# A change to a kernel

A Trainium2 kernel in Tile for eight cores. Each change is traced through the code before it is run; then its result is given, and at the end why.

## The inputs

From the reference program:

~~~python
D_MODEL = 1024
BATCH = 1
SEQ = 512
DEPTH = 2
CHUNK = 64
N_MIXERS = 2
EPS = 1e-6
SSD_EXPAND = 2
SSD_D_INNER = SSD_EXPAND * D_MODEL
SSD_HEAD_DIM = 64
SSD_N_HEADS = SSD_D_INNER // SSD_HEAD_DIM
SSD_N_GROUPS = 8
SSD_HEADS_PER_GROUP = SSD_N_HEADS // SSD_N_GROUPS
SSD_D_STATE = 128
SSD_CONV_W = 4
SSD_BC_DIM = SSD_N_GROUPS * SSD_D_STATE
SSD_CONV_DIM = SSD_D_INNER + 2 * SSD_BC_DIM
SSD_IN_DIM = SSD_D_INNER + SSD_CONV_DIM + SSD_N_HEADS
SC_WIDTH = D_MODEL
SC_CONV_W = 3
FFN_HIDDEN = 2816
FFN_CONV_W = 3
N_SSD_LAYERS = (DEPTH + 1) // 2
N_SC_LAYERS = DEPTH // 2
kernel_name = "hybrid_ssd_shortconv_convffn_sandwich"
_drawn_inputs = setup_float32
def setup_float32(seed: int = 0) -> dict:
    key = jax.random.key(0)
    ks = jax.random.split(key, 20)
    f32 = jnp.float32
    nrm = lambda k, shape, s: jax.random.normal(k, shape, f32) * s
    x = jax.random.normal(ks[0], (BATCH, SEQ, D_MODEL), f32)
    gains = lambda k: 1.0 + nrm(k, (DEPTH, D_MODEL), 0.02)
    dt0 = jnp.exp(jax.random.uniform(ks[8], (N_SSD_LAYERS, SSD_N_HEADS), f32,
                                     np.float32(np.log(1e-3)), np.float32(np.log(1e-1))))
    return {
        "x": x,
        "mix_pre_g": gains(ks[1]),
        "mix_post_g": gains(ks[2]),
        "ffn_pre_g": gains(ks[3]),
        "ffn_post_g": gains(ks[4]),
        "ssd_w_in": nrm(ks[5], (N_SSD_LAYERS, D_MODEL, SSD_IN_DIM), D_MODEL ** -0.5),
        "ssd_conv_w": nrm(ks[6], (N_SSD_LAYERS, SSD_CONV_W, SSD_CONV_DIM), SSD_CONV_W ** -0.5),
        "ssd_conv_b": nrm(ks[7], (N_SSD_LAYERS, SSD_CONV_DIM), 0.01),
        "ssd_dt_bias": dt0 + jnp.log(-jnp.expm1(-dt0)),
        "ssd_A_log": jnp.log(jax.random.uniform(ks[9], (N_SSD_LAYERS, SSD_N_HEADS), f32, 1.0, 16.0)),
        "ssd_D": 1.0 + nrm(ks[10], (N_SSD_LAYERS, SSD_N_HEADS), 0.1),
        "ssd_norm_w": 1.0 + nrm(ks[11], (N_SSD_LAYERS, SSD_D_INNER), 0.02),
        "ssd_w_out": nrm(ks[12], (N_SSD_LAYERS, SSD_D_INNER, D_MODEL), SSD_D_INNER ** -0.5),
        "sc_w_in": nrm(ks[13], (N_SC_LAYERS, D_MODEL, 3 * SC_WIDTH), D_MODEL ** -0.5),
        "sc_conv_w": nrm(ks[14], (N_SC_LAYERS, SC_CONV_W, SC_WIDTH), SC_CONV_W ** -0.5),
        "sc_w_out": nrm(ks[15], (N_SC_LAYERS, SC_WIDTH, D_MODEL), SC_WIDTH ** -0.5),
        "ffn_w_up": nrm(ks[16], (DEPTH, D_MODEL, 2 * FFN_HIDDEN), D_MODEL ** -0.5),
        "ffn_conv_w": nrm(ks[17], (DEPTH, FFN_CONV_W, FFN_HIDDEN), FFN_CONV_W ** -0.5),
        "ffn_conv_b": nrm(ks[18], (DEPTH, FFN_HIDDEN), 0.01),
        "ffn_w_down": nrm(ks[19], (DEPTH, FFN_HIDDEN, D_MODEL), FFN_HIDDEN ** -0.5),
    }
def setup_float32(seed=0):
    import zlib
    import numpy as np
    out = dict(_drawn_inputs(seed))
    spreads = {}
    factors = {'ffn_post_g': 3.155, 'ssd_conv_b': 3.454, 'ffn_conv_b': 6.286}
    for name, (base, spread) in spreads.items():
        noise = np.random.default_rng([zlib.crc32(name.encode()), seed]).standard_normal(out[name].shape)
        drawn = base * np.exp(spread * noise) if base else spread * noise
        out[name] = __import__('jax').numpy.asarray(drawn.astype(out[name].dtype))
    for name, factor in factors.items():
        out[name] = (out[name] * factor).astype(out[name].dtype)
    return out
def setup_inputs():
    return {k: jnp.asarray(v).astype(jnp.bfloat16) for k, v in setup_float32(0).items()}
~~~

## The kernel

This version passes the check below.

~~~python
import concourse.bass as bass
from concourse import mybir
from concourse.masks import make_identity
A = mybir.AluOpType
F = mybir.ActivationFunctionType
BF = mybir.dt.bfloat16
F32 = mybir.dt.float32
ALL = ("core_a", "core_b", "hbm")
RG = [list(range(8))]
EPS = 1e-6
NJ = 4
T = 128
D = 1024
def input_shard_spec():
    return {
        "ssd_w_out": (None, ALL, None),
        "ffn_w_down": (None, ALL, None),
        "sc_w_out": (None, ALL, None),
        "ssd_norm_w": (None, ALL),
        "sc_conv_w": (None, None, ALL),
        "ffn_conv_w": (None, None, ALL),
        "ffn_conv_b": (None, ALL),
        "ssd_dt_bias": (None, ALL),
        "ssd_A_log": (None, ALL),
        "ssd_D": (None, ALL),
    }
def kernel(tc, ins, outs):
    from contextlib import ExitStack
    with ExitStack() as ctx:
        _Kernel(tc, ins, outs, ctx).build()
class _Kernel:
    def __init__(self, tc, ins, outs, ctx):
        self.tc, self.nc, self.ins, self.out = tc, tc.nc, ins, outs[0]
        self.ctx = ctx
        pool = lambda name, bufs, **k: ctx.enter_context(tc.tile_pool(name=name, bufs=bufs, **k))
        self.const = pool("const", 1)
        self.work = pool("work", 2)
        self.small = pool("small", 2)
        self.ps = pool("ps", 2, space=bass.MemoryType.PSUM)
        self.ps1 = pool("ps1", 1, space=bass.MemoryType.PSUM)
    def c(self, name, shape, dt=BF):
        return self.const.tile(shape, dt, name=name)
    def w(self, tag, shape, dt=BF):
        return self.work.tile(shape, dt, name=tag, tag=tag)
    def s(self, tag, shape, dt=F32):
        return self.small.tile(shape, dt, name=tag, tag=tag)
    def p(self, tag, shape, dt=F32):
        return (self.ps if tag in ("u2", "dn") else self.ps1).tile(shape, dt, name="ps_" + tag, tag=tag)
    def constants(self):
        nc = self.nc
        self.ident = self.c("ident", [128, 128])
        make_identity(nc, self.ident[:])
        self.ident4 = self.c("ident4", [4, 4], F32)
        nc.vector.tensor_copy(self.ident4[:], self.ident[0:4, 0:4])
        self.tri = self.c("tri", [128, 128])
        nc.gpsimd.memset(self.tri[:], 1.0)
        nc.gpsimd.affine_select(out=self.tri[:], in_=self.tri[:], compare_op=A.is_ge, fill=0.0, base=0,
                                pattern=[[1, 128]], channel_multiplier=-1)
        self.ones = self.c("ones", [128, 128])
        nc.gpsimd.memset(self.ones[:], 1.0)
        self.epst = self.c("epst", [128, 1], F32)
        nc.vector.memset(self.epst[:], EPS)
        self.sel = self.c("sel", [128, 16])
        with nc.allow_low_precision("0/1 selection matrix, exact"):
            nc.vector.tensor_reduce(out=self.sel[:], in_=self.ident[:].rearrange("p (s t) -> p t s", s=8),
                                    axis=mybir.AxisListType.X, op=A.add)
        self.eps2 = self.c("eps2", [128, 1], F32)
        nc.vector.memset(self.eps2[:], EPS * EPS)
        self.sele = self.c("sele", [128, 16])
        nc.vector.tensor_scalar(self.sele[:], self.sel[:], EPS * D / 2048, None, A.mult)
        self.mask4 = self.c("mask4", [128, 4, 128])
        for h in range(4):
            nc.vector.tensor_scalar(self.mask4[:, h, :], self.tri[:], 30000.0, -30000.0, A.mult, A.add)
    def loads(self):
        nc, ins = self.nc, self.ins
        pid = nc.sync.partition_id()
        def ld(out, in_):
            return nc.sync.dma_start(out=out, in_=in_)
        later = self.later = []
        cw, cb = ins["ssd_conv_w"], ins["ssd_conv_b"]
        x = ins["x"]
        self.xo = self.c("xo", [64, D])
        xs = x[0].rearrange("(j t) d -> j t d", j=NJ)[:, bass.ds(pid * 16, 16), :]
        ld(self.xo[:], xs)
        self.pr0 = self.c("pr0", [2, D])
        ld(self.pr0[:], ins["mix_pre_g"][:, :])
        wi = ins["ssd_w_in"][0].rearrange("(k p) c -> p k c", p=128)
        self.wx = self.c("wx", [128, 8, 256])
        self.wb = self.c("wb", [128, 8, 128])
        self.wc = self.c("wc", [128, 8, 128])
        self.wz = self.c("wz", [128, 8, 256])
        self.wdt = self.c("wdt", [128, 8, 4])
        ld(self.wx[:], wi[:, :, bass.ds(pid * 256 + 2048, 256)])
        ld(self.wb[:], wi[:, :, bass.ds(pid * 128 + 4096, 128)])
        ld(self.wdt[:], wi[:, :, bass.ds(pid * 4 + 6144, 4)])
        ld(self.wc[:], wi[:, :, bass.ds(pid * 128 + 5120, 128)])
        self.hp = self.c("hp", [128, 3, 4])
        self.prow = self.c("prow", [32, D])
        prow = self.prow
        nc.vector.memset(prow[:], 0.0)
        self.brow = self.c("brow", [128, 512])
        nc.vector.memset(self.brow[:], 0.0)
        ld(self.hp[:, 0, :], ins["ssd_dt_bias"][0:1, :].to_broadcast([128, 4]))
        ld(self.hp[:, 1, :], ins["ssd_A_log"][0:1, :].to_broadcast([128, 4]))
        ld(self.brow[0:1, 0:256], cb[:, bass.ds(pid * 256, 256)])
        ld(self.brow[0:1, 256:384], cb[:, bass.ds(pid * 128 + 2048, 128)])
        ld(self.brow[0:1, 384:512], cb[:, bass.ds(pid * 128 + 3072, 128)])
        ld(self.hp[:, 2, :], ins["ssd_D"][0:1, :].to_broadcast([128, 4]))
        pa = nc.gpsimd.partition_id()
        la = lambda out, in_: nc.gpsimd.dma_start(out=out, in_=in_)
        la(prow[8:12, 0:256], cw[0, :, bass.ds(pa * 256, 256)])
        la(prow[8:12, 256:384], cw[0, :, bass.ds(pa * 128 + 2048, 128)])
        la(prow[8:12, 384:512], cw[0, :, bass.ds(pa * 128 + 3072, 128)])
        def add(out, in_):
            later.append(lambda: ld(out, in_))
        for k in (0, 4):
            add(self.wz[:, k:k + 4, :], wi[:, k:k + 4, bass.ds(pid * 256, 256)])
        add(prow[13:14, 0:256], ins["ssd_norm_w"][0:1, :])
        for i, n in enumerate(("mix_pre_g", "mix_post_g", "ffn_pre_g", "ffn_post_g")):
            add(prow[2 * i:2 * i + 2, :], ins[n][:, :])
        add(prow[14:17, 0:128], ins["sc_conv_w"][0, :, :])
        add(prow[17:23, 0:352], ins["ffn_conv_w"][:, :, :].rearrange("l t i -> (l t) i"))
        add(prow[23:25, 0:352], ins["ffn_conv_b"][:, :])
        self.wo = self.c("wo", [128, 2, D])
        for b in range(2):
            add(self.wo[:, b, :], ins["ssd_w_out"][0, b * 128:b * 128 + 128, :])
        self.wg, self.wv, self.wd = [], [], []
        self.wsc = self.c("wsc", [128, 8, 3, 128])
        self.wso = self.c("wso", [128, D])
        for l in range(2):
            up = ins["ffn_w_up"][l].rearrange("(k p) c -> p k c", p=128)
            dn = ins["ffn_w_down"][l]
            g = self.c(f"wg{l}", [128, 8, 384])
            v = self.c(f"wv{l}", [128, 8, 384])
            d = self.c(f"wd{l}", [128, 3, D])
            nc.gpsimd.memset(g[:, :, 352:384], 0.0)
            nc.gpsimd.memset(v[:, :, 352:384], 0.0)
            for t, o in ((g, 0), (v, 2816)):
                for k in range(0, 8, 2):
                    add(t[:, k:k + 2, 0:352], up[:, k:k + 2, bass.ds(pid * 352 + o, 352)])
            for b, n in enumerate((128, 128, 96)):
                add(d[0:n, b, :], dn[b * 128:b * 128 + n, :])
            self.wg.append(g)
            self.wv.append(v)
            self.wd.append(d)
            if l == 0:
                ws = ins["sc_w_in"][0].rearrange("(k p) c -> p k c", p=128)
                for i in range(3):
                    for k in (0, 4):
                        add(self.wsc[:, k:k + 4, i, :], ws[:, k:k + 4, bass.ds(pid * 128 + i * 1024, 128)])
                add(self.wso[:], ins["sc_w_out"][0])
    def fetch(self, n, after=True):
        for _ in range(n):
            if self.later:
                i = self.later.pop(0)()
                if after:
                    self.tc.add_manual_dep(
                        i.ins, self.mark.ins.name,
                        mybir.DependencyInfo(mybir.DependencyClass.Sync, mybir.DependencyReason.DATA),
                        reason="pace the weight loads")
    def own_tokens(self):
        nc = self.nc
        px = self.p("u1", [128, 8, 64], BF)
        for k in range(8):
            nc.tensor.transpose(px[:, k, :], self.xo[:, k * 128:(k + 1) * 128], self.ident[0:64, 0:64])
        sq = self.w("sgs", [128, 8, 64])
        nc.scalar.activation(sq[:], px[:], F.Square)
        ss = self.p("ch", [128, 64])[:]
        for k in range(8):
            nc.tensor.matmul(ss, self.ones[:], sq[:, k, :], start=k == 0, stop=k == 7)
        pg = self.p("u2", [128, 8, 2], BF)
        for k in range(8):
            nc.tensor.transpose(pg[:, k, :], self.pr0[:, k * 128:(k + 1) * 128], self.ident[0:2, 0:2])
        g0 = self.c("g0", [128, 8], F32)
        nc.vector.tensor_copy(g0[:], pg[:, :, 0])
        xg = self.w("sgl", [128, 8, 64], F32)
        nc.vector.tensor_tensor(xg[:], px[:], g0[:].unsqueeze(2).to_broadcast([128, 8, 64]), A.mult)
        r = self.rstd(ss, D, [128, 64], "r0")
        for j in range(NJ):
            ob = self.s(f"ob0{j}", [128, 8, 16], BF)
            t = slice(16 * j, 16 * j + 16)
            self.mark = nc.vector.tensor_tensor(ob[:], xg[:, :, t], r[:, t].unsqueeze(1).to_broadcast([128, 8, 16]), A.mult)
            self.gather(0, j, ob)
        self.res = []
        for j in range(NJ):
            q = self.c(f"res{j}", [128, 8, 16], F32)
            nc.vector.tensor_copy(q[:], px[:, :, 16 * j:16 * j + 16])
            self.res.append(q)
    def warm(self, n):
        scr = self.p("cv", [128, 512])
        for _ in range(n):
            self.nc.tensor.matmul(scr[:], self.ident[:], self.mask4[:].rearrange("p h l -> p (h l)"), start=True, stop=True)
    def conv_params(self):
        nc = self.nc
        pt = self.p("u2", [128, 4, 32], BF)
        for k in range(4):
            nc.tensor.transpose(pt[:, k, :], self.prow[:, k * 128:(k + 1) * 128], self.ident[0:32, 0:32])
        self.cwt = self.c("cwt", [128, 4, 4], F32)
        nc.vector.tensor_copy(self.cwt[:], pt[:, :, 8:12])
        self.dg = self.c("dg", [128, 16, 128])
        for b in range(4):
            for t in range(4):
                nc.vector.tensor_scalar(self.dg[:, 4 * b + t, :], self.ident[:], self.cwt[:, b, t:t + 1], None, A.mult)
    def params(self):
        nc = self.nc
        pt = self.p("u2", [128, 8, 32], BF)
        for k in range(8):
            nc.tensor.transpose(pt[:, k, :], self.prow[:, k * 128:(k + 1) * 128], self.ident[0:32, 0:32])
        self.prm = self.c("prm", [128, 8, 32], F32)
        nc.vector.tensor_copy(self.prm[:], pt[:])
        prm = self.prm
        self.g_post = [prm[:, :, 2], prm[:, :, 6], prm[:, :, 3], prm[:, :, 7]]
        self.g_next = [prm[:, :, 4], prm[:, :, 1], prm[:, :, 5], None]
        self.dch = self.c("dch", [128, 2], F32)
        hd = self.hp[:, 2, :].rearrange("p (b e) -> p e b", e=2)
        for e in range(2):
            nc.vector.tensor_copy(self.dch[64 * e:64 * e + 64, :], hd[64 * e:64 * e + 64, e, :])
        self.dgd = self.c("dgd", [128, 2, 128])
        for b in range(2):
            nc.vector.tensor_scalar(self.dgd[:, b, :], self.ident[:], self.dch[:, b:b + 1], None, A.mult)
        for b in range(2):
            nc.vector.tensor_scalar(self.wo[:, b, :], self.wo[:, b, :], prm[:, b, 13:14], None, A.mult)
    def rstd(self, ss, n, shape, tag, eps=None):
        nc = self.nc
        l = self.s(tag + "l", shape)
        nc.scalar.activation(l[:], ss, F.Ln, bias=(eps or self.epst)[:], scale=1.0 / n)
        r = self.s(tag + "r", shape)
        nc.scalar.activation(r[:], l[:], F.Exp, scale=-0.5)
        return r
    def gather(self, s, j, ob):
        cc, hr = self.cc, self.hr[s, j]
        sem = cc.sems[16 + s * NJ + j]
        inc = cc.remote_dma_broadcast_einops(hr[:], ob[:].rearrange("p k t -> p (k t)"), remote_sem=sem,
                                             repeat="R p f -> S p R f")
        cc.wait_inc(sem, inc, acquire=[hr[:]])
        hv = hr[:].rearrange("p r (k t) -> p r k t", k=8)
        self.h[s, j] = lambda k: hv[:, :, k, :]
    def dt_all(self):
        nc = self.nc
        nega = self.c("nega", [128, 4], F32)
        nc.scalar.activation(nega[:], self.hp[:, 1, :], F.Exp)
        nc.vector.tensor_scalar(nega[:], nega[:], -1.0, None, A.mult)
        pd = self.p("sm", [128, 3, 16])
        pdt = self.p("dn", [4, 512])
        for j in range(NJ):
            self.in_proj(pdt[:, j * T:(j + 1) * T], lambda k: self.wdt[:, k, :], self.h[0, j])
        dtt = self.c("dtt", [4, 512], F32)
        nc.scalar.copy(dtt[:], pdt[:])
        yield
        for j in range(NJ):
            nc.tensor.transpose(pd[:, 0, 4 * j:4 * j + 4], dtt[:, j * T:(j + 1) * T], self.ident4[:])
        b44 = lambda v: v.unsqueeze(1).to_broadcast([128, 4, 4])
        sh = [128, 4, 4]
        v = self.c("dtv", sh, F32)
        nc.vector.tensor_tensor(v[:], pd[:, 0, :].rearrange("p (j h) -> p j h", j=4), b44(self.hp[:, 0, :]), A.add)
        e = self.c("dte", sh, F32)
        nc.scalar.activation(e[:], v[:], F.Abs)
        nc.scalar.activation(e[:], e[:], F.Exp, scale=-1.0)
        nc.scalar.activation(e[:], e[:], F.Ln, bias=1.0)
        self.dt = self.c("dt", sh, F32)
        nc.vector.scalar_tensor_tensor(self.dt[:], v[:], 0.0, e[:], A.max, A.add)
        a = self.c("dta", sh, F32)
        nc.vector.tensor_tensor(a[:], self.dt[:], b44(nega[:]), A.mult)
        ab = self.c("dtab", [128, 2, 16])
        self.ab = ab
        af = a[:].rearrange("p j h -> p (j h)")
        nc.vector.tensor_copy(ab[:, 0, :], af)
        nc.vector.tensor_tensor(ab[:, 1, :], af, ab[:, 0, :], A.subtract)
        yield
        for i in range(2):
            nc.tensor.matmul(pd[:, 1, :], self.tri[:], ab[:, i, :], start=i == 0, stop=i == 1)
        for i in range(2):
            nc.tensor.matmul(pd[:, 2, :], self.ones[:], ab[:, i, :], start=i == 0, stop=i == 1)
        self.nacs = self.c("nacs", [128, 16], F32)
        nc.vector.tensor_scalar(self.nacs[:], pd[:, 1, :], -1.0, None, A.mult)
        self.dec = self.c("dec", [128, 16], F32)
        nc.vector.tensor_tensor(self.dec[:], pd[:, 2, :], self.nacs[:], A.add)
        nc.scalar.activation(self.dec[:], self.dec[:], F.Exp)
        self.etot = self.c("etot", [128, 16], F32)
        nc.scalar.activation(self.etot[:], pd[:, 2, :], F.Exp)
        yield
    def decay(self, j):
        nc, ab = self.nc, self.ab
        rb = self.p("u1", [128, 4, 128])
        for hd in range(4):
            for i in range(2):
                c = 4 * j + hd
                nc.tensor.matmul(rb[:, hd, :], ab[:, i, c:c + 1].to_broadcast([128, 128]), self.tri[:],
                                 start=hd == 0 and i == 0, stop=True, skip_group_check=True)
        et = None
        if j > 0:
            et = self.w("et", [128, 4, 128])
            nc.scalar.activation(et[:], rb[:], F.Exp)
            yield
        nc.tensor.matmul(rb[:].rearrange("p h l -> p (h l)"), self.ident[:],
                         self.mask4[:].rearrange("p h l -> p (h l)"), start=False, stop=True, skip_group_check=True)
        lt = self.w("lt", [128, 4, 128])
        for hd in range(4):
            nc.scalar.activation(lt[:, hd, :], rb[:, hd, :], F.Exp, bias=self.nacs[:, 4 * j + hd:4 * j + hd + 1])
        self.ssd[j] = (et, lt)
        yield
    def sigmoid(self, src, shape, tag):
        nc = self.nc
        n = shape[1]
        e = self.w("sge", [128, 4, 128])[:, 0:n, :]
        nc.scalar.activation(e, src, F.Exp, scale=-1.0)
        nc.vector.tensor_scalar(e, e, 1e18, None, A.min)
        l = self.w("sgl", [128, 4, 128], F32)[:, 0:n, :]
        nc.scalar.activation(l, e, F.Ln, bias=1.0)
        sg = self.w("sgs", [128, 4, 128])[:, 0:n, :]
        nc.scalar.activation(sg, l, F.Exp, scale=-1.0)
        return sg
    def conv(self, out, buf, src, taps, w, bias):
        nc = self.nc
        for b in range(src.shape[1]):
            nc.scalar.activation(out[:, b, :], src[:, b, :], F.Identity, scale=w(b, taps - 1),
                                 bias=0.0 if bias is None else bias(b))
        for b in range(src.shape[1]):
            for t in range(taps - 1):
                nc.vector.scalar_tensor_tensor(out[:, b, :], buf[:, b, t:t + T], w(b, t), out[:, b, :], A.mult, A.add)
    def padded(self, key, j, blocks, pad):
        nc = self.nc
        t = self.w(f"pad{key}", [128, blocks, pad + T])
        if j == 0:
            nc.gpsimd.memset(t[:, :, 0:pad], 0.0)
        else:
            nc.gpsimd.tensor_copy(t[:, :, 0:pad], self.prev[key][:, :, T:T + pad])
        self.prev[key] = t
        return t
    def in_proj(self, dst, wt, h):
        for k in range(8):
            self.mark = self.nc.tensor.matmul(dst, wt(k), h(k), start=k == 0, stop=k == 7)
    def ssd_x(self, j):
        nc = self.nc
        h = self.h[0, j]
        pa = self.p("u1", [128, 4, 128])
        for b, wt in enumerate((self.wx[:, :, 0:128], self.wx[:, :, 128:256], self.wb[:], self.wc[:])):
            self.in_proj(pa[:, b, :], lambda k: wt[:, k, :], h)
        xb = self.padded("ssd", j, 4, 3)
        nc.scalar.copy(xb[:, :, 3:], pa[:])
        self.mid[0, j] = {"xb": xb}
    def ssd_z(self, j):
        nc = self.nc
        pz = self.p("u2", [128, 2, 128])
        for b in range(2):
            self.in_proj(pz[:, b, :], lambda k: self.wz[:, k, b * 128:b * 128 + 128], self.h[0, j])
            if b == 0:
                yield
        zs = self.sigmoid(pz[:], [128, 2, 128], "sz")
        zg = self.w("zg", [128, 2, 128])
        nc.vector.tensor_tensor(zg[:], pz[:], zs, A.mult)
        self.mid[0, j]["zg"] = zg
        yield
    def ssd_conv(self, j):
        nc, xb = self.nc, self.mid[0, j]["xb"]
        cv = self.p("cv", [128, 4, 128])
        for b in range(4):
            for t in range(4):
                nc.tensor.matmul(cv[:, b, :], self.dg[:, 4 * b + t, :], xb[:, b, t:t + T], start=t == 0, stop=False)
            nc.tensor.matmul(cv[:, b, :], self.brow[:, b * 128:b * 128 + 128], self.ones[:], start=False, stop=True)
        sg = self.sigmoid(cv[:], [128, 4, 128], "sx")
        xs = self.w("xs", [128, 4, 128])
        nc.vector.tensor_tensor(xs[:], cv[:], sg, A.mult)
        self.mid[0, j]["xs"] = xs
    def ssd_b(self, j):
        nc, m = self.nc, self.mid[0, j]
        et, lt = self.ssd[j]
        xs = m["xs"]
        sm = m["sm"] = self.p("sm", [128, 400])
        cb = sm[:, 0:128]
        nc.tensor.matmul(cb, xs[:, 2, :], xs[:, 3, :], start=True, stop=True)
        tr = self.p("u2", [128, 3, 128], BF)
        for b in range(3):
            nc.tensor.transpose(tr[:, b, :], xs[:, b, :], self.ident[:])
        xdt = m["xdt"] = self.w("xdt", [128, 4, 64])
        nc.vector.tensor_tensor(xdt[:], tr[:, 0:2, :].rearrange("p b (e q) -> p (b e) q", e=2),
                                self.dt[:, j, :].unsqueeze(2).to_broadcast([128, 4, 64]), A.mult)
        pl = m["pl"] = self.w("pl", [128, 4, 128])
        nc.vector.tensor_tensor(pl[:], lt[:], cb.unsqueeze(1).to_broadcast([128, 4, 128]), A.mult)
        if j > 0:
            ct = m["ct"] = self.w("ct", [128, 4, 128])
            nc.vector.tensor_tensor(ct[:], et[:], xs[:, 3:4, :].to_broadcast([128, 4, 128]), A.mult)
        if 0 < j < NJ - 1:
            sd = m["sd"] = self.w("stated", [128, 4, 64], F32)
            nc.gpsimd.tensor_tensor(sd[:], self.state[:],
                                    self.etot[:, 4 * j:4 * j + 4].unsqueeze(2).to_broadcast([128, 4, 64]), A.mult)
        if j < NJ - 1:
            bt = m["bt"] = self.w("bt", [128, 128])
            nc.scalar.copy(bt[:], tr[:, 2, :])
            xdd = m["xdd"] = self.w("xdd", [128, 4, 64])
            nc.gpsimd.tensor_tensor(xdd[:], xdt[:], self.dec[:, 4 * j:4 * j + 4].unsqueeze(2).to_broadcast([128, 4, 64]),
                                    A.mult)
    def ssd_y(self, j):
        nc, m = self.nc, self.mid[0, j]
        xs, xdt, pl = m["xs"], m["xdt"], m["pl"]
        y = self.p("u2", [128, 2, 128])
        for b in range(2):
            nc.tensor.matmul(y[:, b, :], self.dgd[:, b, :], xs[:, b, :], start=b == 0, stop=False, skip_group_check=True)
        for hd in range(4):
            o = y[64 * (hd % 2):64 * (hd % 2) + 64, hd // 2, :]
            nc.tensor.matmul(o, xdt[:, hd, :], pl[:, hd, :], start=False, stop=j == 0, skip_group_check=True)
            if j > 0:
                nc.tensor.matmul(o, self.stateb[:, hd, :], m["ct"][:, hd, :], start=False, stop=True,
                                 skip_group_check=True)
        if j < NJ - 1:
            sn = m["sm"][:, 128:384].rearrange("p (h q) -> p h q", h=4)
            nc.tensor.matmul(m["sm"][:, 128:384], m["bt"][:], m["xdd"][:].rearrange("p h q -> p (h q)"), start=True,
                             stop=True)
            st = self.w("state", [128, 4, 64], F32)
            if j == 0:
                nc.vector.tensor_copy(st[:], sn)
            else:
                sd = m["sd"]
                nc.vector.tensor_tensor(st[:], sd[:], sn, A.add)
            sb = self.w("stateb", [128, 4, 64])
            nc.gpsimd.tensor_copy(sb[:], st[:])
            self.state, self.stateb = st, sb
        u = m["u"] = self.w("u", [128, 2, 128])
        nc.vector.tensor_tensor(u[:], y[:], m["zg"][:], A.mult)
        uq = m["uq"] = self.w("uq", [128, 2, 128])
        nc.vector.tensor_tensor(uq[:], u[:], u[:], A.mult)
    def ssd_o(self, j):
        nc, m = self.nc, self.mid[0, j]
        sp = m["sm"][:, 384:385]
        for b in range(2):
            nc.tensor.matmul(sp, m["uq"][:, b, :], self.ones[:, 0:1], start=b == 0, stop=b == 1)
        return self.down(0, j, [(m["u"][:, b, :], self.wo[:, b, :]) for b in range(2)], sp)
    def ffn_g(self, s, j):
        nc, l = self.nc, s // 2
        pg = self.p("u1", [128, 3, 128])
        for b in range(3):
            self.in_proj(pg[:, b, :], lambda k: self.wg[l][:, k, b * 128:b * 128 + 128], self.h[s, j])
        gb = self.padded(f"ffn{l}", j, 3, 2)
        nc.scalar.copy(gb[:, :, 2:], pg[:])
        cv = self.w("fcv", [128, 3, 128])
        self.conv(cv, gb, pg, 3, lambda b, t: self.prm[:, b, 17 + 3 * l + t:18 + 3 * l + t],
                  lambda b: self.prm[:, b, 23 + l:24 + l])
        self.mid[s, j] = {"cv": cv, "sg": self.sigmoid(cv[:], [128, 3, 128], "fs")}
    def ffn_v(self, s, j):
        nc, l, m = self.nc, s // 2, self.mid[s, j]
        pv = self.p("u2", [128, 3, 128])
        for b in range(3):
            self.in_proj(pv[:, b, :], lambda k: self.wv[l][:, k, b * 128:b * 128 + 128], self.h[s, j])
            if b == 1:
                yield
        gv = self.w("fgv", [128, 3, 128])
        nc.vector.tensor_tensor(gv[:], m["cv"][:], pv[:], A.mult)
        hid = m["hid"] = self.w("fhid", [128, 3, 128])
        nc.vector.tensor_tensor(hid[:], gv[:], m["sg"], A.mult)
        yield
    def ffn_d(self, s, j):
        hid, wd = self.mid[s, j]["hid"], self.wd[s // 2]
        return self.down(s, j, [(hid[0:n, b, :], wd[0:n, b, :]) for b, n in enumerate((128, 128, 96))])
    def sc_i(self, j):
        nc = self.nc
        pc = self.p("u1", [128, 128])
        self.in_proj(pc[:], lambda k: self.wsc[:, k, 1, :], self.h[2, j])
        gg = self.w("scg", [128, 128])
        nc.scalar.copy(gg[:], pc[:])
        ub = self.padded("sc", j, 1, 2)
        yield
        pv = self.p("cv", [128, 128])
        self.in_proj(pv[:], lambda k: self.wsc[:, k, 2, :], self.h[2, j])
        nc.vector.tensor_tensor(ub[:, 0, 2:], gg[:], pv[:], A.mult)
        cv = self.w("sccv", [128, 1, 128])
        self.conv(cv, ub, ub[:, :, 2:], 3, lambda b, t: self.prm[:, b, 14 + t:15 + t], None)
        self.mid[2, j] = cv
        yield
    def sc_g(self, j):
        nc = self.nc
        pb = self.p("u2", [128, 128])
        self.in_proj(pb[:], lambda k: self.wsc[:, k, 0, :], self.h[2, j])
        hid = self.w("schid", [128, 128])
        nc.vector.tensor_tensor(hid[:], self.mid[2, j][:, 0, :], pb[:], A.mult)
        self.mid[2, j] = hid
        yield
    def sc_d(self, j):
        return self.down(2, j, [(self.mid[2, j][:], self.wso[:])])
    def down(self, s, j, pairs, ssq=None):
        nc, cc = self.nc, self.cc
        extra = 8 if s == 0 else 0
        snd = self.w("snd", [128, D + 8])[:, 0:D + extra]
        for n in range(2):
            dn = self.p("dn", [128, 512])
            for b, (l, r) in enumerate(pairs):
                nc.tensor.matmul(dn[:], l, r[:, n * 512:n * 512 + 512], start=b == 0, stop=b == len(pairs) - 1)
            if n == 0:
                nc.scalar.copy(snd[:, 0:512], dn[:])
                yield
            else:
                nc.vector.tensor_copy(snd[:, 512:1024], dn[:])
        if ssq is not None:
            nc.vector.tensor_copy(snd[:, D:D + extra], ssq.to_broadcast([128, extra]))
        rv = self.rv[s, j]
        sem = cc.sems[s * NJ + j]
        inc = cc.remote_dma_broadcast_einops(rv[:], snd, remote_sem=sem, rearrange="R (S t) d -> S (R t) d",
                                             sizes={"S": 8, "R": 8})
        cc.wait_inc(sem, inc, acquire=[rv[:]])
        yield
    def chain(self, s, j):
        nc, cc = self.nc, self.cc
        rv = self.rv[s, j]
        ch = self.p("ch", [128, 10, 16])
        mt = ch[:, 0:8, :]
        st = ch[:, 8:10, :] if s == 0 else self.p("sm", [128, 2, 16])
        for k in range(8):
            nc.tensor.matmul(mt[:, k, :], rv[:, k * 128:k * 128 + 128], self.sel[:], start=True, stop=True)
        sq = self.s("csq", [128, 8, 16], BF)
        nc.scalar.activation(sq[:], mt, F.Square)
        mg = self.s("cmg", [128, 8, 16])
        bc = lambda g: g.unsqueeze(2).to_broadcast([128, 8, 16])
        rbc = lambda r: r[:].unsqueeze(1).to_broadcast([128, 8, 16])
        nc.vector.tensor_tensor(mg[:], mt, bc(self.g_post[s]), A.mult)
        yield
        for k in range(8):
            nc.tensor.matmul(st[:, 0, :], self.ones[:], sq[:, k, :], start=k == 0, stop=k == 7 and s > 0)
        if s == 0:
            nc.tensor.matmul(st[:, 0, :], rv[:, D:D + 1].to_broadcast([128, 128]), self.sele[:], start=False, stop=True)
        r1 = self.rstd(st[:, 0, :], D, [128, 16], "c1", self.eps2 if s == 0 else self.epst)
        nc.vector.tensor_tensor(mg[:], mg[:], rbc(r1), A.mult)
        res = self.res[j]
        if s < 3:
            nc.vector.tensor_tensor(res[:], res[:], mg[:], A.add)
            sq2 = self.s("csq2", [128, 8, 16], BF)
            nc.scalar.activation(sq2[:], res[:], F.Square)
            yield
            xg = self.s("cxg", [128, 8, 16])
            nc.gpsimd.tensor_tensor(xg[:], res[:], bc(self.g_next[s]), A.mult)
            for k in range(8):
                nc.tensor.matmul(st[:, 1, :], self.ones[:], sq2[:, k, :], start=k == 0, stop=k == 7)
            r2 = self.rstd(st[:, 1, :], D, [128, 16], "c2")
            ob = self.s("cob", [128, 8, 16], BF)
            nc.vector.tensor_tensor(ob[:], xg[:], rbc(r2), A.mult)
            self.gather(s + 1, j, ob)
        else:
            ob = self.s("cob", [128, 8, 16], BF)
            nc.vector.tensor_tensor(ob[:], res[:], mg[:], A.add)
            yield
            ot = self.w("snd", [128, D + 8])
            pos = [self.p(t, [16, 4, 128], BF) for t in ("cv", "sm")]
            for k in range(8):
                nc.tensor.transpose(pos[k // 4][:, k % 4, :], ob[:, k, :], self.ident[:])
            for i in range(2):
                src = ot[0:16, 512 * i:512 * i + 512]
                pin = pos[i][:].rearrange("p k t -> p (k t)")
                if i == 0:
                    nc.vector.tensor_copy(src, pin)
                else:
                    nc.scalar.copy(src, pin)
                q = 16 * (2 * j + i)
                dst = self.last[q:q + 16]
                sem = cc.sems[32 + 2 * j + i]
                inc = cc.remote_dma_broadcast_einops(dst, src, remote_sem=sem, repeat="R p f -> S p R f")
                cc.wait_inc(sem, inc, acquire=[dst])
                o = self.out[0, j * T:(j + 1) * T, 512 * i:512 * i + 512]
                nc.sync.dma_start(out=o.rearrange("(r p) d -> p r d", p=16), in_=dst)
        yield
    def front(self, n):
        s, j = divmod(n, NJ)
        if s == 0:
            return lambda: self.ssd_x(j), self.ssd_z(j), lambda: self.ssd_conv(j)
        if s == 2:
            return self.sc_i(j), self.sc_g(j), None
        return lambda: self.ffn_g(s, j), self.ffn_v(s, j), None
    def back(self, n):
        s, j = divmod(n, NJ)
        if s == 0:
            return lambda: self.ssd_b(j), lambda: self.ssd_y(j), lambda: self.ssd_o(j)
        return None, None, lambda: self.sc_d(j) if s == 2 else self.ffn_d(s, j)
    def build(self):
        nc, tc = self.nc, self.tc
        self.h, self.ssd, self.mid, self.prev = {}, {}, {}, {}
        nc.scalar.preload_act_table_set("natural_log_exp_and_others")
        self.constants()
        self.loads()
        self.rv, self.hr = {}, {}
        self.last = self.c("last", [128, 8, 512])
        for s in range(4):
            for j in range(NJ):
                self.rv[s, j] = self.c(f"rv{s}{j}", [128, D + (8 if s == 0 else 0)])
                self.hr[s, j] = self.c(f"hr{s}{j}", [128, 8, 128])
        shared = [t[:] for t in (*self.rv.values(), *self.hr.values(), self.last)]
        with tc.collective(replica_groups=RG, shared_outs=shared, sems=40) as cc:
            self.cc = cc
            with tc.manual_schedule(engines={mybir.EngineType.PE, mybir.EngineType.Pool}):
                self.order()
    def order(self):
        N = 4 * NJ
        tc = self.tc
        chains = {}
        def run(f):
            if f is not None:
                f()
        def step(n):
            if 0 <= n < N:
                if n not in chains:
                    chains[n] = self.chain(*divmod(n, NJ))
                with tc.high_priority(offset=400):
                    next(chains[n], None)
        self.own_tokens()
        self.fetch(2)
        self.warm(12)
        self.conv_params()
        dts = self.dt_all()
        z0 = self.ssd_z(0)
        self.ssd_x(0)
        next(dts)
        self.fetch(8)
        self.ssd_conv(0)
        next(dts)
        self.ssd_x(1)
        self.fetch(2)
        next(dts)
        next(self.decay(0))
        next(z0)
        next(z0)
        self.params()
        d = self.decay(1)
        next(d)
        next(d)
        for n in range(1, N + 3):
            f = self.front(n) if n < N else None
            b = self.back(n - 1) if n <= N else (None, None, None)
            if n >= N:
                for _ in (b[2]() if b[2] else ()):
                    pass
                step(n - 3)
                step(n - 2)
                step(n - 2)
            elif n // NJ == 2:
                next(f[0])
                self.fetch(1)
                step(n - 3)
                step(n - 2)
                for _ in b[2]():
                    pass
                step(n - 2)
                next(f[0], None)
                self.fetch(1)
                next(f[1], None)
            elif n <= NJ:
                if n > 1:
                    run(f[0])
                self.fetch(2)
                with tc.high_priority(offset=300):
                    run(b[0])
                next(f[1], None)
                step(n - 3)
                next(f[1], None)
                dec = self.decay(n + 1) if n < 3 else iter(())
                next(dec, None)
                with tc.high_priority(offset=300):
                    run(b[1])
                next(dec, None)
                step(n - 2)
                run(f[2])
                self.fetch(2)
                d = b[2]()
                next(d)
                step(n - 2)
                next(d)
            else:
                run(f[0])
                self.fetch(1)
                step(n - 3)
                next(f[1])
                step(n - 2)
                next(f[1])
                step(n - 2)
                self.fetch(1)
                for _ in b[2]():
                    pass
~~~

## The check

Each version is built for the chip and then run in the instruction-level simulator with its race detector on. The run must end, and the outputs must be finite and agree with the reference within bounds. A version can fail by a data race, a semaphore race, a deadlock, NaN or inf, wrong values, a read of memory that it has not written, or a refusal by the build. The simulator fills memory that was never written with NaN and refuses most reads of bytes that still belong to an earlier tile. Tile gives a tile its slot at its first write; tiles of one tag take their slots in the order in which the code first writes them, while other ready work may be reordered; a deadlock over slots is found when the kernel is built.

## Change 1, to the kernel above

~~~diff
--- before.py
+++ after.py
@@ -89,10 +89,10 @@
         self.wb = self.c("wb", [128, 8, 128])
         self.wc = self.c("wc", [128, 8, 128])
         self.wz = self.c("wz", [128, 8, 256])
-        self.wdt = self.c("wdt", [128, 8, 4])
+        self.wdt = self.c("wdt", [128, 8, 32])
         ld(self.wx[:], wi[:, :, bass.ds(pid * 256 + 2048, 256)])
+        ld(self.wdt[:], wi[:, :, 6144:6176])
         ld(self.wb[:], wi[:, :, bass.ds(pid * 128 + 4096, 128)])
-        ld(self.wdt[:], wi[:, :, bass.ds(pid * 4 + 6144, 4)])
         ld(self.wc[:], wi[:, :, bass.ds(pid * 128 + 5120, 128)])
         self.hp = self.c("hp", [128, 3, 4])
         self.prow = self.c("prow", [32, D])
@@ -176,18 +176,33 @@
         xg = self.w("sgl", [128, 8, 64], F32)
         nc.vector.tensor_tensor(xg[:], px[:], g0[:].unsqueeze(2).to_broadcast([128, 8, 64]), A.mult)
         r = self.rstd(ss, D, [128, 64], "r0")
+        obs = []
         for j in range(NJ):
             ob = self.s(f"ob0{j}", [128, 8, 16], BF)
             t = slice(16 * j, 16 * j + 16)
             self.mark = nc.vector.tensor_tensor(ob[:], xg[:, :, t], r[:, t].unsqueeze(1).to_broadcast([128, 8, 16]), A.mult)
-            self.gather(0, j, ob)
+            obs.append(ob)
+            if j < 2:
+                self.gather(0, j, ob)
+        pdt = self.p("sm", [16, 4, 32])
+        for j in range(NJ):
+            for k in range(8):
+                nc.tensor.matmul(pdt[:, j, :], obs[j][:, k, :], self.wdt[:, k, :], start=k == 0, stop=k == 7)
+        dsnd = self.c("dsnd", [16, 4, 32], F32)
+        nc.scalar.copy(dsnd[:], pdt[:])
+        cc, sem = self.cc, self.cc.sems[40]
+        inc = cc.remote_dma_broadcast_einops(self.dtr[:], dsnd[:], remote_sem=sem,
+                                             rearrange="R t j (S h) -> S (R t) j h", sizes={"S": 8, "R": 8})
+        cc.wait_inc(sem, inc, acquire=[self.dtr[:]])
+        for j in range(2, NJ):
+            self.gather(0, j, obs[j])
         self.res = []
         for j in range(NJ):
             q = self.c(f"res{j}", [128, 8, 16], F32)
             nc.vector.tensor_copy(q[:], px[:, :, 16 * j:16 * j + 16])
             self.res.append(q)
-    def warm(self, n):
-        scr = self.p("cv", [128, 512])
+    def warm(self, n, tag="cv"):
+        scr = self.p(tag, [128, 512])
         for _ in range(n):
             self.nc.tensor.matmul(scr[:], self.ident[:], self.mask4[:].rearrange("p h l -> p (h l)"), start=True, stop=True)
     def conv_params(self):
@@ -240,19 +255,10 @@
         nega = self.c("nega", [128, 4], F32)
         nc.scalar.activation(nega[:], self.hp[:, 1, :], F.Exp)
         nc.vector.tensor_scalar(nega[:], nega[:], -1.0, None, A.mult)
-        pd = self.p("sm", [128, 3, 16])
-        pdt = self.p("dn", [4, 512])
-        for j in range(NJ):
-            self.in_proj(pdt[:, j * T:(j + 1) * T], lambda k: self.wdt[:, k, :], self.h[0, j])
-        dtt = self.c("dtt", [4, 512], F32)
-        nc.scalar.copy(dtt[:], pdt[:])
-        yield
-        for j in range(NJ):
-            nc.tensor.transpose(pd[:, 0, 4 * j:4 * j + 4], dtt[:, j * T:(j + 1) * T], self.ident4[:])
         b44 = lambda v: v.unsqueeze(1).to_broadcast([128, 4, 4])
         sh = [128, 4, 4]
         v = self.c("dtv", sh, F32)
-        nc.vector.tensor_tensor(v[:], pd[:, 0, :].rearrange("p (j h) -> p j h", j=4), b44(self.hp[:, 0, :]), A.add)
+        nc.vector.tensor_tensor(v[:], self.dtr[:], b44(self.hp[:, 0, :]), A.add)
         e = self.c("dte", sh, F32)
         nc.scalar.activation(e[:], v[:], F.Abs)
         nc.scalar.activation(e[:], e[:], F.Exp, scale=-1.0)
@@ -261,27 +267,28 @@
         nc.vector.scalar_tensor_tensor(self.dt[:], v[:], 0.0, e[:], A.max, A.add)
         a = self.c("dta", sh, F32)
         nc.vector.tensor_tensor(a[:], self.dt[:], b44(nega[:]), A.mult)
-        ab = self.c("dtab", [128, 2, 16])
-        self.ab = ab
+        ab = self.ab = self.c("dtab", [128, 2, 16])
+        nab = self.nab = self.c("dtnab", [128, 2, 16])
         af = a[:].rearrange("p j h -> p (j h)")
         nc.vector.tensor_copy(ab[:, 0, :], af)
         nc.vector.tensor_tensor(ab[:, 1, :], af, ab[:, 0, :], A.subtract)
-        yield
+        nc.vector.tensor_scalar(nab[:], ab[:], -1.0, None, A.mult)
+        pd = self.p("sm", [128, 3, 16])
         for i in range(2):
             nc.tensor.matmul(pd[:, 1, :], self.tri[:], ab[:, i, :], start=i == 0, stop=i == 1)
         for i in range(2):
             nc.tensor.matmul(pd[:, 2, :], self.ones[:], ab[:, i, :], start=i == 0, stop=i == 1)
-        self.nacs = self.c("nacs", [128, 16], F32)
-        nc.vector.tensor_scalar(self.nacs[:], pd[:, 1, :], -1.0, None, A.mult)
+        nacs = self.c("nacs", [128, 16], F32)
+        nc.vector.tensor_scalar(nacs[:], pd[:, 1, :], -1.0, None, A.mult)
         self.dec = self.c("dec", [128, 16], F32)
-        nc.vector.tensor_tensor(self.dec[:], pd[:, 2, :], self.nacs[:], A.add)
+        nc.vector.tensor_tensor(self.dec[:], pd[:, 2, :], nacs[:], A.add)
         nc.scalar.activation(self.dec[:], self.dec[:], F.Exp)
         self.etot = self.c("etot", [128, 16], F32)
         nc.scalar.activation(self.etot[:], pd[:, 2, :], F.Exp)
-        yield
     def decay(self, j):
         nc, ab = self.nc, self.ab
-        rb = self.p("u1", [128, 4, 128])
+        rb = self.p("dn", [128, 4, 128])
+        flat = rb[:].rearrange("p h l -> p (h l)")
         for hd in range(4):
             for i in range(2):
                 c = 4 * j + hd
@@ -289,14 +296,16 @@
                                  start=hd == 0 and i == 0, stop=True, skip_group_check=True)
         et = None
         if j > 0:
-            et = self.w("et", [128, 4, 128])
+            et = self.c(f"et{j}", [128, 4, 128])
             nc.scalar.activation(et[:], rb[:], F.Exp)
-            yield
-        nc.tensor.matmul(rb[:].rearrange("p h l -> p (h l)"), self.ident[:],
-                         self.mask4[:].rearrange("p h l -> p (h l)"), start=False, stop=True, skip_group_check=True)
-        lt = self.w("lt", [128, 4, 128])
-        for hd in range(4):
-            nc.scalar.activation(lt[:, hd, :], rb[:, hd, :], F.Exp, bias=self.nacs[:, 4 * j + hd:4 * j + hd + 1])
+        yield
+        for i in range(2):
+            nc.tensor.matmul(flat, self.tri[:], self.nab[:, i, 4 * j:4 * j + 4].unsqueeze(2).to_broadcast([128, 4, 128]),
+                             start=False, stop=True, skip_group_check=True)
+        nc.tensor.matmul(flat, self.ident[:], self.mask4[:].rearrange("p h l -> p (h l)"), start=False, stop=True,
+                         skip_group_check=True)
+        lt = self.c(f"lt{j}", [128, 4, 128])
+        nc.scalar.activation(lt[:], rb[:], F.Exp)
         self.ssd[j] = (et, lt)
         yield
     def sigmoid(self, src, shape, tag):
@@ -338,7 +347,7 @@
             self.in_proj(pa[:, b, :], lambda k: wt[:, k, :], h)
         xb = self.padded("ssd", j, 4, 3)
         nc.scalar.copy(xb[:, :, 3:], pa[:])
-        self.mid[0, j] = {"xb": xb}
+        self.mid.setdefault((0, j), {})["xb"] = xb
     def ssd_z(self, j):
         nc = self.nc
         pz = self.p("u2", [128, 2, 128])
@@ -349,7 +358,7 @@
         zs = self.sigmoid(pz[:], [128, 2, 128], "sz")
         zg = self.w("zg", [128, 2, 128])
         nc.vector.tensor_tensor(zg[:], pz[:], zs, A.mult)
-        self.mid[0, j]["zg"] = zg
+        self.mid.setdefault((0, j), {})["zg"] = zg
         yield
     def ssd_conv(self, j):
         nc, xb = self.nc, self.mid[0, j]["xb"]
@@ -502,7 +511,6 @@
         rv = self.rv[s, j]
         ch = self.p("ch", [128, 10, 16])
         mt = ch[:, 0:8, :]
-        st = ch[:, 8:10, :] if s == 0 else self.p("sm", [128, 2, 16])
         for k in range(8):
             nc.tensor.matmul(mt[:, k, :], rv[:, k * 128:k * 128 + 128], self.sel[:], start=True, stop=True)
         sq = self.s("csq", [128, 8, 16], BF)
@@ -512,6 +520,7 @@
         rbc = lambda r: r[:].unsqueeze(1).to_broadcast([128, 8, 16])
         nc.vector.tensor_tensor(mg[:], mt, bc(self.g_post[s]), A.mult)
         yield
+        st = (ch if s == 0 else self.p("sm", [128, 10, 16]))[:, 8:10, :]
         for k in range(8):
             nc.tensor.matmul(st[:, 0, :], self.ones[:], sq[:, k, :], start=k == 0, stop=k == 7 and s > 0)
         if s == 0:
@@ -524,6 +533,8 @@
             sq2 = self.s("csq2", [128, 8, 16], BF)
             nc.scalar.activation(sq2[:], res[:], F.Square)
             yield
+            if s > 0:
+                st = self.p("sm", [128, 10, 16])[:, 8:10, :]
             xg = self.s("cxg", [128, 8, 16])
             nc.gpsimd.tensor_tensor(xg[:], res[:], bc(self.g_next[s]), A.mult)
             for k in range(8):
@@ -555,18 +566,6 @@
                 o = self.out[0, j * T:(j + 1) * T, 512 * i:512 * i + 512]
                 nc.sync.dma_start(out=o.rearrange("(r p) d -> p r d", p=16), in_=dst)
         yield
-    def front(self, n):
-        s, j = divmod(n, NJ)
-        if s == 0:
-            return lambda: self.ssd_x(j), self.ssd_z(j), lambda: self.ssd_conv(j)
-        if s == 2:
-            return self.sc_i(j), self.sc_g(j), None
-        return lambda: self.ffn_g(s, j), self.ffn_v(s, j), None
-    def back(self, n):
-        s, j = divmod(n, NJ)
-        if s == 0:
-            return lambda: self.ssd_b(j), lambda: self.ssd_y(j), lambda: self.ssd_o(j)
-        return None, None, lambda: self.sc_d(j) if s == 2 else self.ffn_d(s, j)
     def build(self):
         nc, tc = self.nc, self.tc
         self.h, self.ssd, self.mid, self.prev = {}, {}, {}, {}
@@ -579,94 +578,183 @@
             for j in range(NJ):
                 self.rv[s, j] = self.c(f"rv{s}{j}", [128, D + (8 if s == 0 else 0)])
                 self.hr[s, j] = self.c(f"hr{s}{j}", [128, 8, 128])
-        shared = [t[:] for t in (*self.rv.values(), *self.hr.values(), self.last)]
-        with tc.collective(replica_groups=RG, shared_outs=shared, sems=40) as cc:
+        self.dtr = self.c("dtr", [128, 4, 4], F32)
+        shared = [t[:] for t in (self.dtr, *self.rv.values(), *self.hr.values(), self.last)]
+        with tc.collective(replica_groups=RG, shared_outs=shared, sems=41) as cc:
             self.cc = cc
             with tc.manual_schedule(engines={mybir.EngineType.PE, mybir.EngineType.Pool}):
                 self.order()
     def order(self):
         N = 4 * NJ
         tc = self.tc
-        chains = {}
-        def run(f):
-            if f is not None:
-                f()
-        def step(n):
-            if 0 <= n < N:
-                if n not in chains:
-                    chains[n] = self.chain(*divmod(n, NJ))
-                with tc.high_priority(offset=400):
-                    next(chains[n], None)
+        chains, gens = {}, {}
+        def C(n):
+            if n not in chains:
+                chains[n] = self.chain(*divmod(n, NJ))
+            with tc.high_priority(offset=400):
+                next(chains[n])
+        def G(key, make):
+            if key not in gens:
+                gens[key] = make()
+            next(gens[key])
+        def F1(n):
+            s, j = divmod(n, NJ)
+            G(("f1", n), lambda: self.ssd_z(j) if s == 0 else self.sc_g(j) if s == 2 else self.ffn_v(s, j))
+        def F0(n):
+            s, j = divmod(n, NJ)
+            if s == 0:
+                self.ssd_x(j)
+            elif s == 2:
+                G(("f0", n), lambda: self.sc_i(j))
+            else:
+                self.ffn_g(s, j)
+        def O(n):
+            s, j = divmod(n, NJ)
+            G(("o", n), lambda: self.ssd_o(j) if s == 0 else self.sc_d(j) if s == 2 else self.ffn_d(s, j))
+        def DC(j):
+            G(("dc", j), lambda: self.decay(j))
+        def hot(f, j):
+            with tc.high_priority(offset=300):
+                f(j)
+        B = lambda j: hot(self.ssd_b, j)
+        Y = lambda j: hot(self.ssd_y, j)
+        V = self.ssd_conv
         self.own_tokens()
         self.fetch(2)
-        self.warm(12)
+        self.warm(6)
         self.conv_params()
-        dts = self.dt_all()
-        z0 = self.ssd_z(0)
-        self.ssd_x(0)
-        next(dts)
+        F0(0)
+        F0(1)
         self.fetch(8)
-        self.ssd_conv(0)
-        next(dts)
-        self.ssd_x(1)
-        self.fetch(2)
-        next(dts)
-        next(self.decay(0))
-        next(z0)
-        next(z0)
+        self.dt_all()
+        DC(0)
+        DC(0)
+        V(0)
+        DC(1)
+        self.fetch(2)
+        F1(0)
+        F1(0)
+        DC(1)
+        V(1)
+        DC(2)
+        F1(1)
+        F1(1)
+        self.fetch(2)
         self.params()
-        d = self.decay(1)
-        next(d)
-        next(d)
-        for n in range(1, N + 3):
-            f = self.front(n) if n < N else None
-            b = self.back(n - 1) if n <= N else (None, None, None)
-            if n >= N:
-                for _ in (b[2]() if b[2] else ()):
-                    pass
-                step(n - 3)
-                step(n - 2)
-                step(n - 2)
-            elif n // NJ == 2:
-                next(f[0])
-                self.fetch(1)
-                step(n - 3)
-                step(n - 2)
-                for _ in b[2]():
-                    pass
-                step(n - 2)
-                next(f[0], None)
-                self.fetch(1)
-                next(f[1], None)
-            elif n <= NJ:
-                if n > 1:
-                    run(f[0])
-                self.fetch(2)
-                with tc.high_priority(offset=300):
-                    run(b[0])
-                next(f[1], None)
-                step(n - 3)
-                next(f[1], None)
-                dec = self.decay(n + 1) if n < 3 else iter(())
-                next(dec, None)
-                with tc.high_priority(offset=300):
-                    run(b[1])
-                next(dec, None)
-                step(n - 2)
-                run(f[2])
-                self.fetch(2)
-                d = b[2]()
-                next(d)
-                step(n - 2)
-                next(d)
-            else:
-                run(f[0])
-                self.fetch(1)
-                step(n - 3)
-                next(f[1])
-                step(n - 2)
-                next(f[1])
-                step(n - 2)
-                self.fetch(1)
-                for _ in b[2]():
-                    pass
+        DC(2)
+        B(0)
+        DC(3)
+        F0(2)
+        DC(3)
+        Y(0)
+        self.fetch(2)
+        O(0)
+        O(0)
+        B(1)
+        F1(2)
+        F1(2)
+        Y(1)
+        self.fetch(2)
+        C(0)
+        V(2)
+        O(1)
+        C(0)
+        O(1)
+        F0(3)
+        self.fetch(2)
+        B(2)
+        F1(3)
+        C(0)
+        F1(3)
+        Y(2)
+        C(1)
+        self.fetch(2)
+        V(3)
+        O(2)
+        C(1)
+        O(2)
+        F0(4)
+        self.fetch(2)
+        B(3)
+        F1(4)
+        C(1)
+        F1(4)
+        Y(3)
+        C(2)
+        self.fetch(2)
+        O(3)
+        C(2)
+        O(3)
+        def ffn(n):
+            F0(n)
+            self.fetch(1)
+            C(n - 3)
+            F1(n)
+            C(n - 2)
+            F1(n)
+            C(n - 2)
+            self.fetch(1)
+            O(n - 1)
+            O(n - 1)
+        for n in (5, 6, 7):
+            ffn(n)
+        F0(8)
+        C(5)
+        F0(8)
+        F1(8)
+        O(7)
+        self.fetch(1)
+        O(7)
+        C(6)
+        F0(9)
+        C(6)
+        F0(9)
+        F1(9)
+        self.fetch(1)
+        O(8)
+        O(8)
+        C(7)
+        C(6)
+        C(7)
+        O(9)
+        O(9)
+        self.fetch(1)
+        C(8)
+        C(8)
+        C(7)
+        F0(10)
+        F0(10)
+        F1(10)
+        self.fetch(1)
+        C(9)
+        C(8)
+        C(9)
+        F0(11)
+        F0(11)
+        F1(11)
+        self.fetch(1)
+        O(10)
+        O(10)
+        C(9)
+        F0(12)
+        O(11)
+        O(11)
+        self.fetch(2)
+        F1(12)
+        C(10)
+        F1(12)
+        C(10)
+        for n in (13, 14, 15):
+            ffn(n)
+        C(13)
+        O(15)
+        O(15)
+        C(14)
+        C(14)
+        self.warm(3, "u1")
+        C(14)
+        self.warm(2, "u1")
+        C(15)
+        C(15)
+        self.warm(3, "u1")
+        C(15)
~~~

### Trace

1. The diff in order.
 - loads: `wdt` grows to [128,8,32] and takes columns 6144:6176, before `wb`.
 - own_tokens: gathers 0 and 1, then a dt projection in tag "sm" as [16,4,32], `dsnd`, a remote send into `dtr` on `sems[40]`, then gathers 2 and 3.
 - warm: gains a tag argument.
 - dt_all: no longer a generator; reads `dtr`, adds `nab`.
 - decay: moves to tag "dn"; two `nab` matmuls replace the per-head bias; `et{j}`/`lt{j}` go to const.
 - ssd_x and ssd_z: `setdefault`.
 - chain: "sm" is taken per step.
 - build: `dtr` joins `shared_outs`, `sems=41`.
 - order: written out by hand.

2. Is the wider `wdt` load in bounds? SSD_IN_DIM = 2048+4096+32 = 6176, so 6144:6176 is exactly the last 32 columns. `ssd_w_in` is not in the shard spec, so every core holds all of them. The load is traced before own_tokens reads it.

3. Does the dt exchange put each value where the old code had it? `pdt[:, j, :]` = `obs[j][:, k, :]` ([128,16]) transposed, times `wdt[:, k, :]` ([128,32]), summed over k = 0..7: row t, column head. Core R's row t in block j is token 128j+16R+t, from `ds(pid * 16, 16)`. The pattern "R t j (S h) -> S (R t) j h" puts it at partition 16R+t, and destination S gets heads 4S..4S+3, which matches the old `pid * 4 + 6144`. All 128 partitions of `dtr` are written by eight ranks of 16 rows. Both sides are F32, so nothing casts. The four PSUM groups in the bank run one after another, and a later `start` clears bits, not data, as the Trainium skill says in "PSUM — Partial Sum Buffer". The values hold.

4. Semaphore: indices 0–15 go to down, 16–31 to gathers, 32–39 to the output, 40 to dt; `sems=41` covers it. Each is used once, and `wait_inc` with `acquire=[self.dtr[:]]` precedes the read in dt_all. Could the fixed Pool and PE orders make a cycle? The dt send needs PE matmuls that stand before `F0(0)`, and those need only local `obs` and a load. No cycle.

5. decay arithmetic. `tri[k,m]` is 1 for m >= k. The first eight matmuls give acs[l]. The new pair gives sum over k of tri[k,m]·(−ab[k,h]) = −acs[m], constant along l: exactly the old bias. The mask adds 0 or −30000. `nab` is an exact bf16 negation. Are the accumulate bits right? Only hd=0,i=0 has start; hd=1..3 then find clear bits and overwrite, and later matmuls add. `et` reads before the −acs write, an order Tile tracks on the same tile. Flat output against a 3-D moving operand is the form in_proj already uses (`hv[:, :, k, :]` is [128,8,16]). N is 512, one bank.

6. PSUM slots. u2 and dn with two each, u1, ch, cv, sm with one: eight banks. dn: DC(0)a, DC(0)b, DC(1)a, DC(1)b, DC(2)a; rb2 takes rb0's slot after `lt0` is written. DC(3) ends before O(0). sm: pdt, pd, then B(0) held until O(0)'s second half, which comes before B(1); O(1) ends before B(2), O(2) before B(3), O(3) before C(3)... does any chain take sm in between? C(0), C(1), C(2) are s=0 and use `ch`. Chains 4 and up come after O(3). In the tail C(13)'s third step takes sm after its second's reads. ch: C(0) finishes three steps before C(1) starts, C(2) before C(3); for s>0 only step one uses it.

7. Generator counts. `next` has no default now. chain yields three times; C(0) through C(15) counted: C(2) has two calls, then one in ffn(5); C(6) is called after O(7), after F0(9), and after C(7); C(7) and C(8) three each; C(13) two in ffn(15), one after. ssd_z and ffn_v are called twice, sc_g once, sc_i twice, down twice, decay twice. No StopIteration.

8. Producers before readers. h[1,0] from C(0)'s third call precedes F0(4); h[2,1] from C(5) precedes F0(9); h[2,2] from C(6) and h[2,3] from C(7) precede F0(10) and F0(11); h[3,0] from C(8) precedes F0(12), h[3,3] from C(11) precedes F0(15). Each C(n) first step follows O(n)'s second.

9. Weight fetches. Twelve entries are needed by params; 2+8+2+2 = 14 are taken. wg0 (13–16): 22 taken by F0(4). wd0 (to 23) precedes O(4). wsc and wso (to 30): 32 by F0(8). wg1 (to 34): 37 by F0(12). wv1 (to 38): 39 before F1(12). The last, 41, is issued in ffn(13) just before O(12). Each load is traced before its reader.

10. Work tags, two slots. xs2 at V(2) needs Y(0); xs3 needs Y(1); pad slot of xb0 is freed by V(0) before F0(2). zg2 needs Y(0). schid2 needs O(8); schid3 needs O(9). csq2 of 8 takes 6's slot, freed at C(6)'s third call; 9 takes 7's. hid6 needs O(4). All precede.

11. Space, near the limit. const: 1952 (constants) + 20000 (x, in-weights, rows) + 12288 + 36864 + 8192 + 32896 (rv) + 32768 (hr) + 16160 (rest, with et/lt 7168) = 161120. work 20640×2 = 41280. small 3584×2 = 7168. Sum 209568 against about 208 KiB = 212992, the usable size that the Trainium skill gives in "SBUF — State Buffer". About 3.3 KiB spare; it fits unless something unprinted takes more.

12. The `warm(3, "u1")` tiles are written and never read, after F0(15)'s u1 is read. No pending reader.

13. Weighing: no fault stands. The riskiest access is the read of `dtr`, closed by `cc.wait_inc(sem, inc, acquire=[self.dtr[:]])` on its own semaphore. The residual doubts are the narrow space margin and the new einops split on the free axis. The forecast is a pass.

Verdict before the run: it passes the check (chance of passing: 82 in 100).

### Result

The version passed the check.

## Why change 1 passed

A near version deadlocked:

~~~text
concourse.bass_interp.DeadlockException: Deadlock detected!
Tile ps_sm_1859 (needed by I-1872, InstMatmult from kernel.py::525) is waiting for a slot of tag 'sm' of pool 'ps1' (bufs=1); all of that tag's slots are held by ps_sm_1801.
If the tiles on a line above must be live at the same time, raise bufs= for their tag or give some of them another tag.
Core 0, ins I-1873, InstMatmult from kernel.py::525 deadlocked waiting for instruction I-1872, InstMatmult from kernel.py::525 to start in instruction I-1873
Core 0, ins I-1874, InstMatmult from kernel.py::525 deadlocked waiting for instruction I-1873, InstMatmult from kernel.py::525 to start in instruction I-1874
[cut]
~~~

From that version to this one:

~~~diff
--- before.py
+++ after.py
@@ -512,5 +512,4 @@
         ch = self.p("ch", [128, 10, 16])
         mt = ch[:, 0:8, :]
-        st = ch[:, 8:10, :] if s == 0 else self.p("sm", [128, 2, 16])
         for k in range(8):
             nc.tensor.matmul(mt[:, k, :], rv[:, k * 128:k * 128 + 128], self.sel[:], start=True, stop=True)
@@ -522,4 +521,5 @@
         nc.vector.tensor_tensor(mg[:], mt, bc(self.g_post[s]), A.mult)
         yield
+        st = (ch if s == 0 else self.p("sm", [128, 10, 16]))[:, 8:10, :]
         for k in range(8):
             nc.tensor.matmul(st[:, 0, :], self.ones[:], sq[:, k, :], start=k == 0, stop=k == 7 and s > 0)
@@ -534,4 +534,6 @@
             nc.scalar.activation(sq2[:], res[:], F.Square)
             yield
+            if s > 0:
+                st = self.p("sm", [128, 10, 16])[:, 8:10, :]
             xg = self.s("cxg", [128, 8, 16])
             nc.gpsimd.tensor_tensor(xg[:], res[:], bc(self.g_next[s]), A.mult)
~~~

The place that could most easily have broken is the single slot of tag "sm" in chains 4 to 11. `order` issues `C(8)`, `C(8)`, `C(7)`, so chain 8's second step comes before chain 7's third.

In the near version `st = ch[:, 8:10, :] if s == 0 else self.p("sm", [128, 2, 16])` made one tile serve both statistics. Its slot was taken at the `st[:, 0, :]` matmuls of step two and held until r2's Ln had read it in step three. Chain 8's `st[:, 0, :]` matmuls then needed that slot, while the matmuls that would finish chain 7 stood behind them in the fixed PE order.

The message agrees: `ps_sm_1859` waits for `ps_sm_1801`, and by the hunk header kernel.py::525 is the `st[:, 0, :]` matmul. The chains are not named; chains 7 and 8 are likely, since no other pair in the printed order overlaps so.

The line that keeps it right is `st = self.p("sm", [128, 10, 16])[:, 8:10, :]` after the second `yield`, under `if s > 0:`. Step two's tile is now done once r1's Ln has read it. The earlier passing kernel also had the shared tile, but there `step(n - 3)` always preceded `step(n - 2)`. The deciding rule: a tile gets its slot at its first write, as the stated check says, and with one slot for the tag and a fixed PE order that write must not stand ahead of the matmuls that finish the slot's holder.

On a chip. No chip run of this version is shown, and a pass in the simulator leaves that open.

The trace in hindsight. Steps 6 and 7 come nearest to deciding the case: step 6 counts the "sm" holders through O(3) and in the tail, and step 7 records that C(7) and C(8) get three calls each. Neither sets chain 8's second step against chain 7's third, the one place where the old tile deadlocked, so the trace reached the outcome without closing its main risk. Step 10 did run that same order for csq2, correctly.

Recounted: const 161120, work 41280 and small 7168 give 209568 bytes, about 3,200 below about 212,800; the fetch counts 14, 22, 32, 37, 39 and 41 hold. The result settles the two doubts left open, the space margin and the build's acceptance of "R t j (S h) -> S (R t) j h".

To carry over. When a hand-written order interleaves generator steps, check each single-slot PSUM tile that lives across a `yield` against every other generator's first write of that tag before the holder's last step.
